# A change to a kernel

A Trainium2 kernel in raw Bass. Each change is traced through the code before it is run; then its result is given, and at the end why.

## The inputs

From the reference program:

~~~python
D_MODEL = 1024
BATCH = 1
SEQ = 1024
DEPTH = 1
DEC_BATCH = 8
DEC_SEQ = 4
PAST_LEN = 2048
PAGE_SIZE = 128
HEAD_DIM = 64
N_ATT_HEADS = 8
ATT_DIM = N_ATT_HEADS * HEAD_DIM
CONV_DIM = D_MODEL - ATT_DIM
CONV_WIDTH = 3
MIX_IN = 3 * ATT_DIM + 3 * CONV_DIM
SPLITS = (ATT_DIM, 2 * ATT_DIM, 3 * ATT_DIM, 3 * ATT_DIM + CONV_DIM, 3 * ATT_DIM + 2 * CONV_DIM)
DILATED_PATTERNS = ((128, 1), (512, 4), (2048, 16))
ATT_WINDOW_MAX = 2048
Q_BLOCK = 128
N_BUCKETS = 32
MAX_DISTANCE = 2048
N_GROUPS = 4
EXPERTS_PER_GROUP = 8
N_EXPERTS = N_GROUPS * EXPERTS_PER_GROUP
TOP_K = 2
D_EXPERT = 256
D_PLE = 256
EPS = 1e-6
NEG = -1e30
kernel_name = "hybrid_dilated_attn_shortconv_hmoe_step"
_drawn_inputs = setup_inputs
def setup_inputs(seed: int = 0) -> dict:
    key = jax.random.key(seed)
    ks = jax.random.split(key, 26)
    f32 = jnp.float32
    w_buf = min(ATT_WINDOW_MAX, PAST_LEN)
    def nrm(k, shape, scale):
        return scale * jax.random.normal(k, shape, f32)
    def gain(k, shape):
        return 1.0 + 0.1 * jax.random.normal(k, shape, f32)
    return {
        "x_prompt": nrm(ks[0], (BATCH, SEQ, D_MODEL), 1.0),
        "x_sample": nrm(ks[1], (DEC_BATCH, DEC_SEQ, D_MODEL), 1.0),
        "cache_k": nrm(ks[2], (DEPTH, DEC_BATCH, w_buf, N_ATT_HEADS, HEAD_DIM), 1.0),
        "cache_v": nrm(ks[3], (DEPTH, DEC_BATCH, w_buf, N_ATT_HEADS, HEAD_DIM), 1.0),
        "state_conv": nrm(ks[4], (DEPTH, DEC_BATCH, CONV_WIDTH - 1, CONV_DIM), 1.0),
        "p_prompt": nrm(ks[5], (DEPTH, BATCH, SEQ, D_PLE), 1.0),
        "p_sample": nrm(ks[6], (DEPTH, DEC_BATCH, DEC_SEQ, D_PLE), 1.0),
        "rel_bias": nrm(ks[7], (N_BUCKETS, N_ATT_HEADS), 0.5),
        "g_mix": gain(ks[8], (DEPTH, D_MODEL)),
        "w_in": nrm(ks[9], (DEPTH, D_MODEL, MIX_IN), D_MODEL ** -0.5),
        "q_gain": gain(ks[10], (DEPTH, HEAD_DIM)),
        "k_gain": gain(ks[11], (DEPTH, HEAD_DIM)),
        "conv_w": nrm(ks[12], (DEPTH, CONV_WIDTH, CONV_DIM), CONV_WIDTH ** -0.5),
        "g_out_att": gain(ks[13], (DEPTH, ATT_DIM)),
        "g_out_conv": gain(ks[14], (DEPTH, CONV_DIM)),
        "w_out": nrm(ks[15], (DEPTH, D_MODEL, D_MODEL), D_MODEL ** -0.5),
        "g_ffn": gain(ks[16], (DEPTH, D_MODEL)),
        "w_router_group": nrm(ks[17], (DEPTH, D_MODEL, N_GROUPS), D_MODEL ** -0.5),
        "w_router_expert": nrm(ks[18], (DEPTH, D_MODEL, N_EXPERTS), D_MODEL ** -0.5),
        "w_gate": nrm(ks[19], (DEPTH, N_EXPERTS, D_MODEL, D_EXPERT), D_MODEL ** -0.5),
        "w_up": nrm(ks[20], (DEPTH, N_EXPERTS, D_MODEL, D_EXPERT), D_MODEL ** -0.5),
        "w_down": nrm(ks[21], (DEPTH, N_EXPERTS, D_EXPERT, D_MODEL), D_EXPERT ** -0.5),
        "g_ple": gain(ks[22], (DEPTH, D_MODEL)),
        "w_ple_gate": nrm(ks[23], (DEPTH, D_MODEL, D_MODEL), D_MODEL ** -0.5),
        "w_ple_proj": nrm(ks[24], (DEPTH, D_PLE, D_MODEL), D_PLE ** -0.5),
    }
def setup_inputs(seed=0):
    import zlib
    import numpy as np
    out = dict(_drawn_inputs(seed))
    spreads = {}
    factors = {'g_ple': 4.103}
    for name, (base, spread) in spreads.items():
        noise = np.random.default_rng([zlib.crc32(name.encode()), seed]).standard_normal(out[name].shape)
        drawn = base * np.exp(spread * noise) if base else spread * noise
        out[name] = __import__('jax').numpy.asarray(drawn.astype(out[name].dtype))
    for name, factor in factors.items():
        out[name] = (out[name] * factor).astype(out[name].dtype)
    return out
~~~

## The kernel

This version passes the check below. Parts that the changes do not touch are left out, as marked.

~~~python
import math
from contextlib import ExitStack
import numpy as np
import concourse.bass as bass
from concourse import mybir
F32 = mybir.dt.float32
I32 = mybir.dt.int32
BF16 = mybir.dt.bfloat16
ALU = mybir.AluOpType
ACT = mybir.ActivationFunctionType
AX = mybir.AxisListType
P = 128
D = 1024
SEQ = 1024
NB, NT = 8, 4
SAMP = NB * NT
PT = SEQ // P
TILES = PT + 1
TOK = SEQ + SAMP
H, DH = 8, 64
AD = H * DH
CD = D - AD
MIX = 3 * AD + 3 * CD
# ... lines 24 to 26 left out
NG = 4
# ... lines 28 to 52 left out
def constants():
# ... lines 54 to 80 left out
    c["c_mask"] = (r[:, None] % H == np.arange(AD)[None, :] // DH).astype(np.float32)
# ... lines 82 to 97 left out
T = TILES
USES = ((TILES + 1) // 2, TILES // 2)
ORDER = [u for i in range(PT // 2) for u in ((0, PT - 1 - i), (1, i), (1, PT - 1 - i), (0, i))]
def tp_uses(n):
    return sum(-(-(i + 1) // 4) for _, i in ORDER[:n])
def fixed(t):
    return Tile(t, t % 2, t // 2, P if t < PT else SAMP)
# ... lines 105 to 113 left out
def rows_of(prompt, sample, a):
    return sample if a.rows == SAMP else prompt[bass.ds(a.t * P, P), :]
# ... lines 116 to 119 left out
def _build(nc, I, O, ctx):
    sem_cache = {}
    def S(name):
        if name not in sem_cache:
            sem_cache[name] = ctx.enter_context(nc.semaphore(name))
        return sem_cache[name]
# ... lines 126 to 131 left out
    def view(region, at, *dims):
        n = int(np.prod(dims))
        v = region[:, at:at + n]
        if len(dims) == 2:
            v = v.rearrange("p (a b) -> p a b", a=dims[0])
        if len(dims) == 3:
            v = v.rearrange("p (a b c) -> p a b c", a=dims[0], b=dims[1])
        return v
    ident = sb("ident", P)
# ... lines 141 to 149 left out
    gqk = sb("gqk", 2 * DH)
# ... lines 151 to 153 left out
    qts = view(sb("qts", NG * SAMP), 0, NG, SAMP)
    kts = view(sb("kts", NG * SAMP), 0, NG, SAMP)
    R1 = sb("R1", 26880)
    R2 = sb("R2", 12880)
    R3 = sb("R3", 4224)
    R4 = sb("R4", 6144)
    xT = view(R1, 0, DC, TOK)
    wA = view(R1, 8448, DC, 3 * AD)
    wB = [R1[:, 20736 + 3072 * s:20736 + 3072 * (s + 1)].rearrange("p (a b c) -> p a b c", a=DC, b=3) for s in range(2)]
    QT = view(R2, 0, NG, SEQ)
    KT = view(R2, 4096, NG, SEQ)
    V = view(R2, 8192, TILES, H, DH + 1)
    yT = view(R3, 0, CC, TOK)
    x_in = [view(R3, 1024 * s, D) for s in range(2)]
    qk_sq = view(R3, 2048, D)
    junk = R3[:, 3072:3072 + 512].bitcast(BF16)
    bp = R1[0:H, 20736:20736 + ZLEN]
    logp = R4[0:H, 1152:1152 + ZLEN]
    hotp = R4[0:NBUCKET, 2304:2304 + ZLEN]
    hots = R4[:, 3456:3456 + SK + 2 * SAMP]
    relp = R4[0:NBUCKET, 4416:4424]
    relbd = R4[:, 4424:4424 + P]
    st_in = R4[0:16, 4552:4552 + CD]
    xTs = [view(R4, 1024 * s, DC, P) for s in range(2)]
    qk = [view(R4, 2048 + 1024 * s, D) for s in range(2)]
    c_sb = view(R4, 0, TOK)
    u_p = view(R4, 1056, SEQ + 2)
    u_s = view(R4, 2082, NB, NT + 2)
    conv = view(R4, 2130, TOK)
    y_sq = view(R4, 3186, TOK)
    y_sum = view(R4, 4242, TOK)
    new_out = R4[0:18, 5298:5298 + CD]
    KV = [view(R1, 4096 * s, 2, 4, AD) for s in range(3)] + [view(R1, 15872, 2, 4, AD)]
    ktc = view(R1, 12288, NG, SK)
    Z = [view(R1, 15872 + 1024 * s, SEQ) for s in range(4)]
    qst = [view(R1, 19968 + 1024 * s, SEQ) for s in range(2)]
    kst = [view(R1, 12288 + 1024 * s, SEQ) for s in range(2)]
    att = view(R1, 22016, TILES, AD)
    Eb = [view(R4, 1024 * s, SEQ) for s in range(2)]
    PTb = [view(R4, 2048 + 1024 * s, PT, P) for s in range(2)]
    Es = view(R4, 0, SKN)
# ... lines 195 to 203 stand in the diff
    w_rt = view(R1, 10240, DC, RG)
    x_re = [view(R1, 10528 + 1024 * s, D) for s in range(2)]
    m_st = [view(R1, 12576 + 1024 * s, D) for s in range(2)]
    mT = [view(R1, 14624 + 1024 * s, DC, P) for s in range(2)]
    at_st = [view(R1, 16672 + 512 * s, AD) for s in range(2)]
    y_st = [view(R1, 17696 + 512 * s, CC, P) for s in range(2)]
    atT = [view(R1, 18720 + 512 * s, CC, P) for s in range(2)]
    junkE = R1[:, 19744:19744 + 512].bitcast(BF16)
    h = view(R2, 0, TILES, D)
    scratch_at = [18432]
    def scratch(*dims):
        at = scratch_at[0]
        scratch_at[0] += int(np.prod(dims))
        assert scratch_at[0] <= 26624
        return view(R1, at, *dims)
    r_ms, r_h1, r_h2, r_t, r_tot, r_rank, r_a = (scratch(T, NE) for _ in range(7))
    r_cum = scratch(T + 1, NE)
    r_big = scratch(NE, NTH - 1)
    r_ov = scratch(4, NE)
    r_bb = scratch(NOV, NE)
    r_be = scratch(NOV)
    r_hg, r_hg2, r_ge = (scratch(T, GROUPS) for _ in range(3))
    r_c10 = scratch(T, NTH - 1)
    r_mg, r_ig, r_m1, r_i1, r_m2, r_i2, r_rk, r_bs, r_c, r_s, r_z, r_x, r_gw, r_e2 = (scratch(T) for _ in range(14))
    pos_i = sb("pos_i", 2 * TILES, I32)
    code = sb("code", 4 * TILES, I32)
    blk = sb("blk", NOV)
    ov_e = sb("ov_e", NOV, I32)
    small_i = sb("small_i", 4, I32)
    lg = sb("lg", TILES * RG)[:, :].rearrange("p (t c) -> p t c", t=TILES)
    SLOTS = [R4[:, 0:6144]] + [R1[:, 6144 * s:6144 * (s + 1)] for s in range(3)]
    wg = [s[:, 0:2048].rearrange("p (c f) -> p c f", c=DC) for s in SLOTS]
    wu = [s[:, 2048:4096].rearrange("p (c f) -> p c f", c=DC) for s in SLOTS]
    wd = [s[:, 4096:6144].rearrange("p (c f) -> p c f", c=2) for s in SLOTS]
    xg = [R3[0:CAP, 1024 * s:1024 * (s + 1)] for s in range(2)]
    xgT = [view(R3, 2048 + DC * CAP * s, DC, CAP) for s in range(2)]
    hT = [view(bias_s, 2 * CAP * s, 2, CAP) for s in range(2)]
    yo = [R2[0:CAP, 10240 + 1024 * s:10240 + 1024 * (s + 1)] for s in range(2)]
    sg = [view(R2, 12288 + 2 * CAP * s, 2, CAP) for s in range(2)]
    lists = sb("lists", 2 * NBLK, I32)
    idx_c = sb("idx_c", 4, I32)
    w_pg = view(R1, 18432, DC, D)
    w_pp = view(R1, 0, 2, D)
    y0 = [view(R1, 2048 + 1024 * s, D) for s in range(2)]
    y1 = [view(R1, 4096 + 1024 * s, D) for s in range(2)]
    h2 = [view(R1, 6144 + 1024 * s, D) for s in range(2)]
    hn = [view(R1, 8192 + 1024 * s, D) for s in range(2)]
    hnT = [view(R1, 10240 + 1024 * s, DC, P) for s in range(2)]
    gs = [view(R1, 12288 + 1024 * s, D) for s in range(2)]
    ot = [view(R1, 14336 + 1024 * s, D) for s in range(2)]
    p_in = [view(R1, 16384 + 256 * s, PLE) for s in range(2)]
    pT = [view(R1, 16896 + 256 * s, 2, P) for s in range(2)]
    junkH = R1[:, 17408:17408 + 512].bitcast(BF16)
# ... lines 257 to 259 left out
    nmax, den, rden = small[:, 54:56], small[:, 56:72], small[:, 72:88]
# ... lines 261 to 266 left out
    bank = [ctx.enter_context(nc.psum_tensor(f"pair{i}", [P, 1024], F32)) for i in range(4)]
    bk = [bank[i // 2][:, 512 * (i % 2):512 * (i % 2) + 512] for i in range(8)]
# ... lines 269 to 279 left out
    def _(sp):
        def const(dst, src):
            sp.dma_start(dst, src).then_inc(S("const_in"), 16)
        const(ident[:, :], I["c_ident"])
# ... lines 284 to 301 left out
        const(gqk[:, 0:DH], I["q_gain"][0:1, :].broadcast_to([P, DH]))
# ... lines 303 to 308 left out
        sp.dma_start(gqk[:, DH:2 * DH], I["k_gain"][0:1, :].broadcast_to([P, DH])).then_inc(S("relbd_in"), 16)
        load_x(fixed(1))
        for part in range(3):
            sp.dma_start(wA[:, :, AD * part:AD * part + AD],
                         w_in_r[:, :, AD * part:AD * part + AD]).then_inc(S(f"wA_in{part}"), 16)
# ... lines 314 to 320 left out
        def load_z(hd, s):
            sp.dma_start(Z[s], bass.AP(brev.tensor, ZLEN * hd, [[1, P], [1, SEQ]])).then_inc(S(f"att_in{s}"), 16)
        for s in range(4):
            load_z(s, s)
        for pair in range(2):
            sp.wait_ge(S("scored"), 16 * (pair + 1))
            for s in (2 * pair, 2 * pair + 1):
# ... lines 328 to 331 left out
        const(mask, I["c_mask"])
        const(sel, I["c_sel"])
        for g in range(2):
            for kind in range(2):
                for bb in range(4):
# ... lines 337 to 348 left out
                    sp.dma_start(KV[bb][0:FAR, 1, :, :].rearrange("p a d -> p (a d)"),
                                 src[0:16 * FAR, :].rearrange("(p a) d -> p (a d)", a=16)[:, 0:NT * AD]).then_inc(S(f"att_in{bb}"), 16)
# ... lines 351 to 383 left out
        with sp.If(over > 0):
            for s in range(4):
                load_expert(sp.value_load(ov_e[0:1, s:s + 1], min_val=0, max_val=NE - 1), s)
            with sp.Fori(1, NOV // 4) as i:
                for s in range(4):
                    sp.wait_ge(S("y_full"), 2 * NE + 8 * i + 2 * s - 6)
                    load_expert(sp.value_load(ov_e[0:1, bass.ds(4 * i + s, 1)], min_val=0, max_val=NE - 1), s)
# ... lines 391 to 397 left out
        def load_h(a):
# ... lines 399 to 401 left out
            lo = y_dram[SEQ:TOK, :] if a.rows == SAMP else y_dram[bass.ds(a.t * P, P), :]
            hi = y_dram[TOK + SEQ:2 * TOK, :] if a.rows == SAMP else y_dram[TOK:2 * TOK, :][bass.ds(a.t * P, P), :]
# ... lines 404 to 410 left out
    def _(pool):
        pool.memset(relbd, 0.0).then_inc(S("relbd_zero"), 1)
        pool.memset(eps, EPS).then_inc(S("ones_set"), 1)
        pool.memset(V[:, :, :, DH:DH + 1], 1.0).then_inc(S("ones_set"), 1)
# ... lines 415 to 420 left out
        def xt_copy(a):
            pool.wait_ge(S("xT_done"), 2 * a.t + 2)
            pool.tensor_copy(xT[:, :, bass.ds(a.t * P, a.rows)], xTs[a.u][:, :, 0:a.rows]).then_inc(S("xT_kept"), 1)
        def store_kv(a):
# ... lines 425 to 427 left out
            pool.dma_start(kd, qk[a.u][0:a.rows, AD:2 * AD]).then_inc(S(f"out{a.u}"), 16)
            pool.wait_ge(S("prj_free"), 3 * a.t + 3)
            pool.dma_start(vd.rearrange("r (h d) -> r h d", h=H), V[0:a.rows, a.t, :, 0:DH]).then_inc(S("v_out"), 16)
# ... lines 431 to 445 left out
        def copies(a):
# ... lines 447 to 449 left out
            pool.tensor_copy(at_st[a.u][0:a.rows, :], att[0:a.rows, a.t, :]).then_inc(S("at_copied"), 1)
            pool.tensor_tensor(y_st[a.u][:, :, 0:a.rows], yT[:, :, bass.ds(a.t * P, a.rows)],
                               gconv[:, :].unsqueeze(2).broadcast_to([P, CC, a.rows]), ALU.mult).then_inc(S("y_copied"), 1)
        def store_m(a):
            pool.wait_ge(S("m_done"), a.t + 1)
            pool.dma_start(m_dram[SEQ:TOK, :] if a.rows == SAMP else m_dram[bass.ds(a.t * P, P), :],
# ... lines 456 to 467 left out
        for k in range(2):
            pool.wait_ge(S("pos_done"), k + 1)
            for t in range(TILES):
                n = P if t < PT else SAMP
                pool.indirect_dma_start(out=list_dram, out_offset=bass.IndirectOffsetOnAxis(ap=pos_i[0:n, TILES * k + t:TILES * k + t + 1], axis=0),
# ... lines 473 to 480 left out
        def gather(n, u):
            if not (isinstance(n, int) and n < 2):
                pool.wait_ge(S("rowsT_full"), 2 * n - 2)
            pool.tensor_copy(idx_c[0:CAP, u:u + 1], lists[0:CAP, bass.ds(2 * n, 1)]).then_inc(S("src_idx"), 1)
            pool.wait_ge(S("src_idx"), n + 1)
            waits_end(pool, S("pool_seen"))
            pool.indirect_dma_start(out=xg[u], out_offset=None, in_=m_dram,
                                    in_offset=bass.IndirectOffsetOnAxis(ap=idx_c[0:CAP, u:u + 1], axis=0),
                                    bounds_check=TOK - 1, oob_is_err=False).then_inc(S(f"rows_in{u}"), 16)
        def scatter(n, u, k):
            if not (isinstance(n, int) and n < 2):
                pool.wait_ge(S(f"rows_out{u}"), 16 * k)
            pool.tensor_copy(idx_c[0:CAP, 2 + u:3 + u], lists[0:CAP, bass.ds(2 * n + 1, 1)]).then_inc(S("dst_idx"), 1)
# ... lines 494 to 496 left out
            pool.indirect_dma_start(out=y_dram, out_offset=bass.IndirectOffsetOnAxis(ap=idx_c[0:CAP, 2 + u:3 + u], axis=0),
# ... lines 498 to 527 left out
    def _(act):
# ... lines 529 to 543 left out
        def evac_qkv(a):
# ... lines 545 to 549 left out
            act.activation(qk[a.u][0:n, 0:AD], bk[4][0:n, :], ACT.Copy).then_inc(S("prj_free"), 1)
            act.wait_ge(S("prj_full"), 3 * a.t + 2)
            act.activation(qk[a.u][0:n, AD:2 * AD], bk[5][0:n, :], ACT.Copy).then_inc(S("prj_free"), 1)
            act.wait_ge(S("prj_full"), 3 * a.t + 3)
            act.activation(V[0:n, a.t, :, 0:DH], bk[6][0:n, :].rearrange("p (h d) -> p h d", h=H), ACT.Copy).then_inc(S("prj_free"), 1)
# ... lines 555 to 559 left out
            root(hd_r[0:n, :], hd_s[0:n, :], DH).then_inc(S("mean"), 1)
        def evac_qkT(a):
            n = a.rows
            act.wait_ge(S("qkT_full"), 2 * a.t + 1)
            dq = qts[:, :, :] if n == SAMP else QT[:, :, bass.ds(a.t * P, P)]
            dk = kts[:, :, :] if n == SAMP else KT[:, :, bass.ds(a.t * P, P)]
            src = bk[2].rearrange("p (g n) -> p g n", g=NG)
            if n == P:
                src = src[:, :, ::-1]
            act.activation(dq, src[:, :, 0:n], ACT.Copy).then_inc(S("qkT_free"), 1)
            act.wait_ge(S("qkT_full"), 2 * a.t + 2)
            act.activation(dk, bk[3].rearrange("p (g n) -> p g n", g=NG)[:, :, 0:n], ACT.Copy).then_inc(S("qkT_done"), 1)
        square_x(fixed(0))
        scale_x(fixed(0))
        def step(prev, cur, nxt):
            if nxt is not None:
                square_x(nxt)
                scale_x(nxt)
            evac_qkv(cur)
            if prev is not None:
                evac_qkT(prev)
        over_tiles(act, step)
        evac_qkT(fixed(8))
        for q in range(CC):
            for j, (lo, n) in enumerate(((0, 512), (512, 512), (SEQ, SAMP))):
                act.wait_ge(S("cC_full"), 3 * q + j + 1)
                if q >= 1 and j == 0:
                    act.wait_ge(S("u_done"), 3 * q)
                if q == 0 and j == 0:
                    act.wait_ge(S("xT_kept"), TILES)
                    act.wait_ge(S("prj_full"), 3 * TILES)
                act.activation(c_sb[:, lo:lo + n], bk[(3 * q + j) % 2][:, 0:n], ACT.Copy).then_inc(S("cC_done"), 1)
            act.wait_ge(S("y_done"), 3 * (q + 1))
            if q >= 1:
                act.wait_ge(S("y_sum"), q)
            act.activation(y_sq, yT[:, q, :], ACT.Square).then_inc(S("y_sq"), 1)
        act.wait_ge(S("ssc"), 3)
        root(rc, ssc, CD).then_inc(S("ssc"), 1)
        with act.Fori(0, 2) as it:
            for pp in range(2):
                def exp(n):
                    hh, i = ORDER[n]
                    act.wait_ge(S("scored"), 32 * it + 16 * pp + n + 1)
                    w = P * (i + 1)
                    act.activation(Eb[n % 2][:, 0:w], Eb[n % 2][:, 0:w], ACT.Exp, bias=nmax[:, n % 2:n % 2 + 1],
                                   scale=-1.0).then_inc(S("exp_done"), 1)
# ... lines 606 to 612 stand in the diff
                        act.activation(PTb[n % 2][:, j0:j0 + m, :],
                                       bk[4 + t_use[0] % 2].rearrange("p (a b) -> p a b", b=P)[:, 0:m, ::-1],
                                       ACT.Copy).then_inc(S("tp_free"), 1)
                        t_use[0] += 1
                exp(0)
                exp(1)
                for n in range(16):
                    evac_pt(n)
                    if n + 2 < 16:
                        exp(n + 2)
        with act.Fori(0, 2) as g:
            for bb in range(4):
                for gg in range(NG):
                    act.wait_ge(S("kn_full"), 16 * g + 4 * bb + gg + 1)
                    if gg == 0:
                        act.wait_ge(S("ss_done"), 4 * g + bb)
                    act.activation(ktc[:, gg, 0:NEAR], bk[2 + gg % 2], ACT.Copy).then_inc(S("kn_free"), 1)
            act.wait_ge(S("ss_scored"), g + 1)
            act.activation(Es, Es, ACT.Exp, bias=nms, scale=-1.0, accum_out=dens).then_inc(S("ss_exp"), 1)
            act.wait_ge(S("st_full"), 3 * g + 1)
            act.activation(PTs[:, 0:4, :].rearrange("p a b -> p (a b)"), bk[2], ACT.Copy).then_inc(S("st_done"), 1)
            act.wait_ge(S("st_full"), 3 * g + 2)
            act.activation(PTs[0:FAR, 4:8, :].rearrange("p a b -> p (a b)"), bk[3][0:FAR, :], ACT.Copy).then_inc(S("st_done"), 1)
            act.wait_ge(S("st_full"), 3 * g + 3)
            act.activation(PTs[0:SAMP, 8, :], bk[4][0:SAMP, 0:P], ACT.Copy).then_inc(S("st_done"), 1)
        def square_att(a):
            act.wait_ge(S("at_copied"), a.t + 1)
            if not a.first:
                act.wait_ge(S("ra_done"), a.t)
            act.activation(junkE[0:a.rows, 0:AD], at_st[a.u][0:a.rows, :], ACT.Square,
                           accum_out=ssa[0:a.rows, a.u:a.u + 1]).then_inc(S("ss"), 1)
            act.wait_ge(S("ss"), a.t + T + 1)
            root(msa[0:a.rows, a.u:a.u + 1], ssa[0:a.rows, a.u:a.u + 1], AD).then_inc(S("ms"), 1)
        def square_h(a):
            act.wait_ge(S("h_done"), 2 * a.t + 2)
            act.activation(junkE[0:a.rows, :], h[0:a.rows, a.t, :], ACT.Square,
                           accum_out=ssh[0:a.rows, a.u:a.u + 1]).then_inc(S("ssh"), 1)
            act.wait_ge(S("ssh"), a.t + 1)
            root(msh[0:a.rows, a.u:a.u + 1], ssh[0:a.rows, a.u:a.u + 1], D).then_inc(S("mean"), 1)
        def evac_mT(a):
            n = a.rows
# ... lines 654 to 722 left out
    def _(dve):
# ... lines 724 to 736 left out
        dve.tensor_scalar(gqk[:, 0:DH], gqk[:, 0:DH], DH ** -0.5, None, ALU.mult).then_inc(S("gq_done"), 1)
        def rstd(a):
            n, u = a.rows, a.u
            dve.wait_ge(S("ms"), a.t + 1)
            dve.reciprocal(rs_x[0:n, u:u + 1], ms_x[0:n, u:u + 1]).then_inc(S("rs_done"), 1)
# ... lines 742 to 752 left out
        def qk_norm(a):
            n, u = a.rows, a.u
            dve.wait_ge(S("qk_sq"), a.t + 1)
            dve.tensor_reduce(hd_s[0:n, :], qk_sq[0:n, :].rearrange("p (h d) -> p h d", d=DH), AX.X, ALU.add).then_inc(S("hd_sum"), 1)
            dve.wait_ge(S("mean"), a.t + 1)
            dve.reciprocal(hd_q[0:n, :], hd_r[0:n, :]).then_inc(S("rstd"), 1)
            dve.wait_ge(S("rstd"), a.t + 1)
            v = qk[u][0:n, :].rearrange("p (h d) -> p h d", d=DH)
            dve.tensor_tensor(v, v, hd_q[0:n, :].unsqueeze(2).broadcast_to([n, 2 * H, DH]), ALU.mult).then_inc(S("scaled"), 1)
            dve.wait_ge(S("scaled"), a.t + 1)
            w = qk[u][0:n, :].rearrange("p (s h d) -> p s h d", s=2, d=DH)
            dve.tensor_tensor(w, w, gqk[0:n, :].rearrange("p (s d) -> p s d", s=2).unsqueeze(2).broadcast_to([n, 2, H, DH]),
# ... lines 765 to 786 left out
                dve.wait_ge(S("cC_done"), 3 * q + j + 1)
                src = bk[2 + (3 * q + j) % 2]
                if j < 2:
                    dve.tensor_tensor(u_p[:, 2 + lo:2 + lo + n], src, c_sb[:, lo:lo + n], ALU.mult).then_inc(S("u_done"), 1)
                else:
                    dve.tensor_tensor(u_s[:, :, 2:NT + 2], src[:, 0:SAMP].rearrange("p (b t) -> p b t", t=NT),
                                      c_sb[:, SEQ:TOK].rearrange("p (b t) -> p b t", t=NT), ALU.mult).then_inc(S("u_done"), 1)
            dve.wait_ge(S("u_done"), 3 * q + 3)
            dve.wait_ge(S("us_pad"), q + 1)
            dve.tensor_copy(u_new[:, 18 * q:18 * q + 2], u_p[:, SEQ:SEQ + 2]).then_inc(S("unew"), 1)
            dve.tensor_copy(u_new[:, 18 * q + 2:18 * q + 18].rearrange("p (b j) -> p b j", j=2),
                            u_s[:, :, NT:NT + 2]).then_inc(S("unew"), 1)
            cs = conv[:, SEQ:TOK].rearrange("p (b t) -> p b t", t=NT)
            for j in range(3):
                w = wj[:, j, q:q + 1]
                if j == 0:
                    dve.tensor_scalar(conv[:, 0:SEQ], u_p[:, 0:SEQ], w, None, ALU.mult).then_inc(S("conv"), 1)
                    dve.tensor_scalar(cs, u_s[:, :, 0:NT], w, None, ALU.mult).then_inc(S("conv"), 1)
                else:
                    dve.wait_ge(S("conv"), 6 * q + 2 * j)
                    dve.scalar_tensor_tensor(conv[:, 0:SEQ], u_p[:, j:j + SEQ], w, conv[:, 0:SEQ], ALU.mult, ALU.add).then_inc(S("conv"), 1)
                    dve.scalar_tensor_tensor(cs, u_s[:, :, j:j + NT], w, cs, ALU.mult, ALU.add).then_inc(S("conv"), 1)
            dve.wait_ge(S("conv"), 6 * q + 6)
            if q == 0:
                dve.wait_ge(S("hd_sum"), TILES)
            for j, (lo, n) in enumerate(((0, 512), (512, 512), (SEQ, SAMP))):
                dve.wait_ge(S("cB_full"), 3 * q + j + 1)
                dve.tensor_tensor(yT[:, q, lo:lo + n], bk[4 + j][:, 0:n], conv[:, lo:lo + n], ALU.mult).then_inc(S("y_done"), 1)
            dve.wait_ge(S("y_sq"), q + 1)
            if q == 0:
                dve.tensor_copy(y_sum, y_sq).then_inc(S("y_sum"), 1)
            else:
                dve.wait_ge(S("y_sum"), q)
                dve.tensor_tensor(y_sum, y_sum, y_sq, ALU.add).then_inc(S("y_sum"), 1)
        dve.wait_ge(S("new_full"), 1)
        dve.tensor_copy(new_out, bk[0][0:18, :]).then_inc(S("new_done"), 1)
        dve.wait_ge(S("ssc_full"), 1)
        dve.memset(ssc, 1.0).then_inc(S("ssc"), 1)
        dve.wait_ge(S("ssc"), 1)
        dve.tensor_copy(ssc[:, 0:PT], bk[7][:, 0:PT]).then_inc(S("ssc"), 1)
        dve.tensor_copy(ssc[0:SAMP, PT:TILES], bk[7][0:SAMP, PT:TILES]).then_inc(S("ssc"), 1)
# ... lines 828 to 838 stand in the diff
                    if n < 2:
                        dve.wait_ge(S(f"att_in{2 * pp + hh}"), 16 * (it + 1))
                    dve.wait_ge(S("s_full"), base + n + 1)
                    dve.wait_ge(S("tp_full"), 24 * (2 * it + pp) + (tp_uses(n - 1) if n >= 2 else 0))
# ... lines 843 to 854 stand in the diff
                for n in range(16):
# ... lines 856 to 862 stand in the diff
        dve.memset(att[0:SAMP, PT, :], 0.0).then_inc(S("qbd_zero"), 1)
        dve.wait_ge(S("qbd_zero"), 2)
        dve.wait_ge(S("const_in"), 16 * (NCONST + 2))
        with dve.Fori(0, 2) as g:
            dve.wait_ge(S("ss_done"), 4 * g)
            for hd in range(H):
                gg, lo = hd // 2, 64 * (hd % 2)
                dve.tensor_copy(qbd[lo:lo + 64, :, gg, :, hd],
                                qts[lo:lo + 64, gg, bass.ds(16 * g, 16)].rearrange("p (b t) -> p b t", t=NT)).then_inc(S("qbd"), 1)
            dve.tensor_copy(sel_st, sel[:, g, :]).then_inc(S("qbd"), 1)
            dve.tensor_copy(bias_s[:, SK:SKN], bias_new[:, bass.ds(SAMP * g, SAMP)]).then_inc(S("qbd"), 1)
            for bb in range(4):
                for gg in range(NG):
                    dve.wait_ge(S("kf_full"), 16 * g + 4 * bb + gg + 1)
                    if gg == 0:
                        dve.wait_ge(S("ss_done"), 4 * g + bb)
                    dve.tensor_copy(ktc[:, gg, NEAR:SK], bk[4 + gg % 2][:, 0:NT * FAR]).then_inc(S("kf_free"), 1)
            dve.wait_ge(S("ss_done"), 4 * g + 4)
            dve.wait_ge(S("qbd"), 10 * g + 10)
            waits_end(dve, S("dve_seen"))
            dve.tensor_tensor_reduce(Es, bank[0][:, 0:SKN], bias_s[:, :], -1.0, 3e38, ALU.add, ALU.min, nms).then_inc(S("ss_scored"), 1)
            dve.wait_ge(S("ss_exp"), g + 1)
            dve.reciprocal(rdens, dens).then_inc(S("rdens"), 1)
            dve.wait_ge(S("rdens"), g + 1)
            dve.wait_ge(S("so_full"), 4 * g + 4)
            dve.scalar_tensor_tensor(masked, bk[6], rdens, mask, ALU.mult, ALU.mult).then_inc(S("masked"), 1)
            dve.wait_ge(S("sum_full"), g + 1)
            dve.tensor_tensor(att[0:SAMP, PT, :], bk[7][0:SAMP, :], att[0:SAMP, PT, :], ALU.add).then_inc(S("sample_done"), 1)
            dve.wait_ge(S("sample_done"), g + 1)
        def ra_of(a):
            n, u = a.rows, a.u
            dve.wait_ge(S("ms"), a.t + T + 1)
            dve.reciprocal(ra[0:n, u:u + 1], msa[0:n, u:u + 1]).then_inc(S("ra_done"), 1)
        def evac_atT(a):
            n = a.rows
            dve.wait_ge(S("atT_full"), a.t + 1)
            dve.tensor_tensor(atT[a.u][:, :, 0:n], bk[4].rearrange("p (g n) -> p g n", g=CC)[:, :, 0:n],
                              gatt[:, :].unsqueeze(2).broadcast_to([P, CC, n]), ALU.mult).then_inc(S("atT_done"), 1)
        def residual(a):
            n, u = a.rows, a.u
            dve.wait_ge(S(f"in{u}"), 16 * (a.k + 1 + USES[u]))
# ... lines 904 to 909 left out
            for j in range(2):
# ... lines 911 to 913 left out
                dve.scalar_tensor_tensor(h[0:n, a.t, c], bk[2 + j][0:n, :], rc[0:n, bass.ds(a.t, 1)], x_re[u][0:n, c],
                                         ALU.mult, ALU.add).then_inc(S("h_done"), 1)
        def make_m(a):
            n, u = a.rows, a.u
            dve.wait_ge(S("mean"), a.t + T + 1)
            dve.reciprocal(rsh[0:n, u:u + 1], msh[0:n, u:u + 1]).then_inc(S("rstd"), 1)
# ... lines 920 to 956 left out
        def first_max(val, width, mx, hot, idx):
            then(dve.tensor_reduce(mx, val, AX.X, ALU.max))
            then(dve.tensor_tensor(hot, val, bc(mx, width), ALU.is_equal))
            it = iota[:, 0:width].unsqueeze(1).broadcast_to([P, T, width])
            then(dve.tensor_scalar(hot, hot, -100.0, 100.0, ALU.mult, ALU.add))
            then(dve.tensor_tensor(hot, hot, it, ALU.add))
            then(dve.tensor_reduce(idx, hot, AX.X, ALU.min))
            then(dve.tensor_tensor(hot, it, bc(idx, width), ALU.is_equal))
# ... lines 965 to 978 left out
        for hot in (r_h1, r_h2):
            then(dve.tensor_scalar(hot[:, PT, :], hot[:, PT, :], misc[:, 63:64], None, ALU.mult))
# ... lines 981 to 1030 left out
        then(dve.reciprocal(w12[:, 0, :], r_gw))
# ... lines 1032 to 1059 left out
        def combine(a):
# ... lines 1061 to 1064 left out
            dve.scalar_tensor_tensor(h2[u][0:n, :], y0[u][0:n, :], w12[0:n, 0, bass.ds(a.t, 1)], h[0:n, a.t, :],
                                     ALU.mult, ALU.add).then_inc(S("scaled"), 1)
            dve.wait_ge(S("scaled"), a.t + T + 1)
            dve.scalar_tensor_tensor(h2[u][0:n, :], y1[u][0:n, :], w12[0:n, 1, bass.ds(a.t, 1)], h2[u][0:n, :],
                                     ALU.mult, ALU.add).then_inc(S("h2_done"), 1)
            dve.wait_ge(S("ms"), a.t + 2 * T + 1)
            dve.reciprocal(rsf[0:n, u:u + 1], msf[0:n, u:u + 1]).then_inc(S("rstd"), 1)
# ... lines 1072 to 1093 left out
    def _(pe):
        mm = pe.matmul
        pe.wait_ge(S("const_in"), 16 * NCONST)
        pe.wait_ge(S("relbd_in"), 16 * 5)
        for j in range(3):
            mm(bk[4 + j][0:H, 0:384], relp, hotp[:, 384 * j:384 * j + 384], start=True, stop=True).then_inc(S("bias_full"), 1)
        mm(bk[2], relbd, hots[:, 0:512], start=True, stop=True).then_inc(S("bias_full"), 1)
        mm(bk[3][:, 0:SK + 2 * SAMP - 512], relbd, hots[:, 512:SK + 2 * SAMP], start=True, stop=True).then_inc(S("bias_full"), 1)
        for q in range(CC):
            last = pe.transpose(bk[7][:, 16 * q:16 * q + 16], st_in[:, P * q:P * q + P], ident[0:16, 0:16])
        last.then_inc(S("bias_full"), 1)
        def trans_x(a):
# ... lines 1106 to 1109 left out
            for j in range(2):
                for c in range(4 * j, 4 * j + 4):
                    last = pe.transpose(bk[j][:, P * (c % 4):P * (c % 4) + n], x_in[a.u][0:n, c:D:DC], ident[0:n, 0:n])
                last.then_inc(S("xT_full"), 1)
        def project(a, part):
# ... lines 1115 to 1117 left out
            for s in (part,):
# ... lines 1119 to 1122 left out
                for c in range(DC):
                    last = mm(bk[4 + s][0:n, :], xTs[a.u][:, c, 0:n], wA[:, c, AD * s:AD * s + AD],
                              start=(c == 0), stop=(c == DC - 1))
                last.then_inc(S("prj_full"), 1)
        def trans_qk(a):
# ... lines 1128 to 1131 left out
            for g in range(NG):
                last = pe.transpose(bk[2][:, P * g:P * g + n], qk[a.u][0:n, P * g:P * g + P], ident[0:n, 0:n])
# ... lines 1134 to 1136 left out
            for g in range(NG):
                last = pe.transpose(bk[3][:, P * g:P * g + n], qk[a.u][0:n, AD + P * g:AD + P * g + P], ident[0:n, 0:n])
# ... lines 1139 to 1148 left out
                trans_qk(prev)
        over_tiles(pe, step)
        trans_qk(fixed(8))
        pe.wait_ge(S("ones_set"), 3)
        pe.wait_ge(S("xT_kept"), TILES)
        pe.wait_ge(S("xT_done"), 2 * TILES)
        pe.wait_ge(S("qkT_done"), TILES)
        pe.wait_ge(S("prj_free"), 3 * TILES)
        for q in range(CC):
            pe.wait_ge(S(f"wB_in{q % 2}"), 16 * (q // 2 + 1))
            for j, (lo, n) in enumerate(((0, 512), (512, 512), (SEQ, SAMP))):
                use = 3 * q + j
                for which, full, b in ((2, "cC_full", use % 2), (0, "ch_full", 2 + use % 2), (1, "cB_full", 4 + j)):
                    if which == 2 and use >= 2:
                        pe.wait_ge(S("cC_done"), use - 1)
                    if which == 0 and use >= 2:
                        pe.wait_ge(S("u_done"), use - 1)
                    if which == 1 and q >= 1:
                        pe.wait_ge(S("y_done"), 3 * (q - 1) + j + 1)
                    for c in range(DC):
                        last = mm(bk[b][:, 0:n], wB[q % 2][:, c, which, :], xT[:, c, lo:lo + n], start=(c == 0), stop=(c == DC - 1))
                    last.then_inc(S(full), 1)
        pe.wait_ge(S("unew"), 2 * CC)
        pe.wait_ge(S("cC_done"), 3 * CC)
        for q in range(CC):
            last = pe.transpose(bk[0][0:18, P * q:P * q + P], u_new[:, 18 * q:18 * q + 18], ident[:, :])
        last.then_inc(S("new_full"), 1)
        pe.wait_ge(S("y_sum"), CC)
        for t in range(TILES):
            n = P if t < PT else SAMP
            last = mm(bk[7][0:n, t:t + 1], y_sum[:, P * t:P * t + n], ones[:, 0:1], start=True, stop=True)
        last.then_inc(S("ssc_full"), 1)
        pe.wait_ge(S("new_done"), 1)
        pe.wait_ge(S("ssc"), 3)
        pe.wait_ge(S("u_done"), 3 * CC)
        pe.wait_ge(S("y_done"), 3 * CC)
        with pe.Fori(0, 2) as it:
            for pp in range(2):
                base = 32 * it + 16 * pp
                t_use = [0]
                def score(n):
# ... lines 1190 to 1196 stand in the diff
                        last = mm(bank[n % 2][:, c0:c0 + m], qst[pp][lo:lo + 64, P * i:P * i + P],
                                  kst[pp][lo:lo + 64, c0:c0 + m], start=True, stop=True)
                    last.then_inc(S("s_full"), 1)
                def trans_p(n):
                    hh, i = ORDER[n]
                    pe.wait_ge(S("exp_done"), base + n + 1)
                    for j0 in range(0, i + 1, 4):
                        m = min(4, i + 1 - j0)
                        if t_use[0] >= 2:
                            pe.wait_ge(S("tp_free"), 48 * it + 24 * pp + t_use[0] - 1)
                        else:
                            pe.wait_ge(S("tp_free"), 48 * it + 24 * pp)
                        for j in range(m):
                            last = pe.transpose(bk[4 + t_use[0] % 2][:, P * j:P * j + P], Eb[n % 2][:, P * (j0 + j):P * (j0 + j) + P], ident[:, :])
                        last.then_inc(S("tp_full"), 1)
                        t_use[0] += 1
                    return t_use[0]
# ... lines 1214 to 1227 stand in the diff
                    uses = trans_p(n)
                    if n + 2 < 16:
# ... lines 1230 to 1237 stand in the diff
                pe.wait_ge(S(f"att_in{bb}"), 32 + 64 * g + 32)
                for gg in range(NG):
                    pe.wait_ge(S("kn_free"), 16 * g + 4 * bb + gg - 1) if (4 * bb + gg) >= 2 else pe.wait_ge(S("st_done"), 3 * g)
                    for r in range(4):
                        last = pe.transpose(bk[2 + gg % 2][:, P * r:P * r + P], KV[bb][:, 0, r, P * gg:P * gg + P], ident[:, :])
                    last.then_inc(S("kn_full"), 1)
                    if 4 * bb + gg >= 2:
                        pe.wait_ge(S("kf_free"), 16 * g + 4 * bb + gg - 1)
                    for r in range(NT):
                        last = pe.transpose(bk[4 + gg % 2][:, FAR * r:FAR * r + FAR], KV[bb][0:FAR, 1, r, P * gg:P * gg + P], ident[0:FAR, 0:FAR])
                    last.then_inc(S("kf_full"), 1)
                pe.wait_ge(S("kn_free"), 16 * g + 4 * bb + 4)
                pe.wait_ge(S("kf_free"), 16 * g + 4 * bb + 4)
                pe.wait_ge(S("qbd"), 10 * g + 10)
                pe.wait_ge(S("ss_scored"), g)
                rows = slice(32 * bb, 32 * bb + 32)
                for gg in range(NG):
                    mm(bk[0][rows, :], qbd[:, bb, gg, :, :].rearrange("p t h -> p (t h)"), ktc[:, gg, 0:NEAR],
                       start=(gg == 0), stop=(gg == NG - 1))
                for gg in range(NG):
                    last = mm(bk[1][rows, 0:SK - NEAR], qbd[:, bb, gg, :, :].rearrange("p t h -> p (t h)"), ktc[:, gg, NEAR:SK],
                              start=(gg == 0), stop=(gg == NG - 1))
                for gg in range(NG):
                    last = mm(bk[1][rows, SK - NEAR:SKN - NEAR], qbd[:, bb, gg, :, :].rearrange("p t h -> p (t h)"), kts[:, gg, :],
                              start=(gg == 0), stop=(gg == NG - 1))
                last.then_inc(S("ss_done"), 1)
            pe.wait_ge(S("ss_exp"), g + 1)
            for r in range(4):
                last = pe.transpose(bk[2][:, P * r:P * r + P], Es[:, P * r:P * r + P], ident[:, :])
            last.then_inc(S("st_full"), 1)
            for r in range(4):
                last = pe.transpose(bk[3][0:FAR, P * r:P * r + P], Es[:, NEAR + FAR * r:NEAR + FAR * r + FAR], ident[:, :])
            last.then_inc(S("st_full"), 1)
            pe.transpose(bk[4][0:SAMP, 0:P], Es[:, SK:SKN], ident[:, :]).then_inc(S("st_full"), 1)
            pe.wait_ge(S("st_done"), 3 * g + 3)
            pe.wait_ge(S("masked"), g)
            for bb in range(4):
                pe.wait_ge(S(f"att_in{bb}"), 32 + 64 * g + 64)
                rows = slice(32 * bb, 32 * bb + 32)
                for r in range(4):
                    mm(bk[6][rows, :], PTs[:, r, rows], KV[bb][:, 0, r, :], start=(r == 0), stop=False)
                for r in range(NT):
                    mm(bk[6][rows, :], PTs[0:FAR, 4 + r, rows], KV[bb][0:FAR, 1, r, :], start=False, stop=False)
                last = mm(bk[6][rows, :].rearrange("p (h d) -> p h d", h=H), PTs[0:SAMP, 8, rows], V[0:SAMP, PT, :, 0:DH], start=False, stop=True)
# ... lines 1282 to 1284 left out
            mm(bk[7][0:SAMP, :], sel_st, masked, start=True, stop=True).then_inc(S("sum_full"), 1)
        def trans_att(a):
# ... lines 1287 to 1290 left out
            for q in range(CC):
                last = pe.transpose(bk[4][:, P * q:P * q + n], at_st[a.u][0:n, P * q:P * q + P], ident[0:n, 0:n])
            last.then_inc(S("atT_full"), 1)
        def out_att(a):
            n = a.rows
            pe.wait_ge(S("atT_done"), a.t + 1)
            for j in range(2):
                if not a.first:
                    pe.wait_ge(S("hA_done"), 2 * a.t + j - 1)
                for q in range(CC):
                    last = mm(bk[j][0:n, :], atT[a.u][:, q, 0:n], w_out[:, q, 512 * j:512 * j + 512], start=(q == 0), stop=(q == CC - 1))
                last.then_inc(S("oA_full"), 1)
        def out_conv(a):
            n = a.rows
            pe.wait_ge(S("y_copied"), a.t + 1)
            for j in range(2):
                if not a.first:
                    pe.wait_ge(S("h_done"), 2 * a.t + j - 1)
                for q in range(CC):
                    last = mm(bk[2 + j][0:n, :], y_st[a.u][:, q, 0:n], w_out[:, CC + q, 512 * j:512 * j + 512], start=(q == 0), stop=(q == CC - 1))
                last.then_inc(S("oC_full"), 1)
        def router(a):
            n = a.rows
            pe.wait_ge(S("m_done"), a.t + 1)
            for j in range(2):
                for c in range(4 * j, 4 * j + 4):
                    last = pe.transpose(bk[5 + j][:, P * (c % 4):P * (c % 4) + n], m_st[a.u][0:n, c:D:DC], ident[0:n, 0:n])
                last.then_inc(S("xT_full"), 1)
        def logits(a):
# ... lines 1320 to 1323 left out
            for c in range(DC):
                last = mm(bk[7][0:n, 0:RG], mT[a.u][:, c, 0:n], w_rt[:, c, :], start=(c == 0), stop=(c == DC - 1))
# ... lines 1326 to 1344 left out
        mm(bk[0][:, 0:TILES * NE], ones[:, :], av, start=True, stop=True).then_inc(S("rank_full"), 1)
        mm(bk[1][:, 0:TILES * NE], tri[:, :], av, start=True, stop=True).then_inc(S("rank_full"), 1)
        pe.wait_ge(S("routed"), 1)
        def trans_rows(n, u, k):
            pe.wait_ge(S(f"rows_in{u}"), 16 * (k + 1))
            for j in range(2):
                for c in range(4 * j, 4 * j + 4):
                    last = pe.transpose(bk[j][:, CAP * (c % 4):CAP * (c % 4) + CAP], xg[u][:, c:D:DC], ident[0:CAP, 0:CAP])
                last.then_inc(S("rowsT_full"), 1)
        def up(n, u, s, k4):
            pe.wait_ge(S("rowsT_done"), 2 * n + 2)
            pe.wait_ge(S(f"w_in{s}"), 48 * (k4 + 1))
            for w, side in ((wg[s], 0), (wu[s], 1)):
                for j in range(2):
                    for c in range(DC):
                        last = mm(bk[2 + u][:, CAP * (2 * side + j):CAP * (2 * side + j) + CAP], w[:, c, j:FE:2], xgT[u][:, c, :],
                                  start=(c == 0), stop=(c == DC - 1))
            last.then_inc(S("gu_full"), 1)
        def down(n, u, s):
            pe.wait_ge(S("hidden"), n + 1)
            for j in range(2):
                if not (isinstance(n, int) and n < 2):
                    pe.wait_ge(S("rows_done"), 2 * n - 3 + j)
                for q in range(2):
                    last = mm(bk[4 + 2 * u + j][0:CAP, :], hT[u][:, q, :], wd[s][:, q, 512 * j:512 * j + 512], start=(q == 0), stop=(q == 1))
# ... lines 1370 to 1399 left out
        def trans_h(a):
# ... lines 1401 to 1404 left out
            for q in range(2):
                last = pe.transpose(bk[6][:, P * q:P * q + n], p_in[a.u][0:n, q:PLE:2], ident[0:n, 0:n])
            last.then_inc(S("pT_full"), 1)
            pe.wait_ge(S("hn_done"), a.t + 1)
            for j in range(2):
                if not a.first:
                    pe.wait_ge(S("mT_done"), 2 * (a.t + T) + j - 1)
                for c in range(4 * j, 4 * j + 4):
                    last = pe.transpose(bk[j][:, P * (c % 4):P * (c % 4) + n], hn[a.u][0:n, c:D:DC], ident[0:n, 0:n])
                last.then_inc(S("xT_full"), 1)
        def gates(a):
            n = a.rows
            pe.wait_ge(S("pT_done"), a.t + 1)
            for j in range(2):
                if not a.first:
                    pe.wait_ge(S("ple_done"), 2 * a.t + j - 1)
                for q in range(2):
                    last = mm(bk[4 + j][0:n, :], pT[a.u][:, q, 0:n], w_pp[:, q, 512 * j:512 * j + 512], start=(q == 0), stop=(q == 1))
                last.then_inc(S("pp_full"), 1)
            pe.wait_ge(S("mT_done"), 2 * (a.t + T) + 2)
            for j in range(2):
                if not a.first:
                    pe.wait_ge(S("gate_done"), 2 * a.t + j - 1)
                for c in range(DC):
                    last = mm(bk[2 + j][0:n, :], hnT[a.u][:, c, 0:n], w_pg[:, c, 512 * j:512 * j + 512], start=(c == 0), stop=(c == DC - 1))
# ... lines 1430 to 1437 left out
OUTS = [(1, SEQ, D), (NB, NT, D), (1, 1, SEQ, H, DH), (1, 1, SEQ, H, DH), (1, 1, 2, CD),
        (1, NB, NT, H, DH), (1, NB, NT, H, DH), (1, NB, 2, CD)]
# ... lines 1440 to 1443 left out
    arrays, I = {}, {}
# ... lines 1445 to 1447 left out
        I[name] = nc.dram_tensor(f"in_{name}", a.shape, mybir.dt.from_np(a.dtype), kind="ExternalInput").ap()
# ... lines 1449 to 1456 left out
~~~

## The check

Each version is built for the chip and then run in the instruction-level simulator with its race detector on. The run must end, and the outputs must be finite and agree with the reference within bounds. A version can fail by a data race, a semaphore race, a deadlock, NaN or inf, wrong values, a read of memory that it has not written, or a refusal by the build. The simulator fills memory that was never written with NaN and refuses most reads of bytes that still belong to an earlier tile.

## Change 1, to the kernel above

~~~diff
--- before.py
+++ after.py
@@ -195,9 +195,11 @@
     PTs = view(R4, 2048, 9, P)
     qbd = R4[:, 4096:4096 + 512].rearrange("p (b g t h) -> p b g t h", b=4, g=NG, t=NT)
     masked = view(R4, 4608, AD)
-    mask = view(R4, 5120, AD)
-    sel = view(R4, 5632, 2, SAMP)
-    sel_st = view(R4, 5696, SAMP)
+    mask = view(R4, 5136, AD)
+    sel = view(R4, 5648, 2, SAMP)
+    sel_st = view(R4, 5712, SAMP)
+    vst = [view(r, at, PT, 2, DH + 1) for r, at in ((R1, 14336), (R4, 4096))]
+    OT = [R4[0:DH + 1, 5744 + P * s:5744 + P * (s + 1)] for s in range(2)]
     w_out = view(R1, 0, 2 * CC, D)
     gffn = view(R1, 8192, D)
     gple = view(R2, 9216, D)
@@ -606,7 +608,7 @@
                 t_use = [0]
                 def evac_pt(n):
                     hh, i = ORDER[n]
-                    act.wait_ge(S("o_full"), 32 * it + 16 * pp + (n - 1 if n >= 2 else 0))
+                    act.wait_ge(S("ot_full"), 32 * it + 16 * pp + (n - 1 if n >= 2 else 0))
                     for j0 in range(0, i + 1, 4):
                         m = min(4, i + 1 - j0)
                         act.wait_ge(S("tp_full"), 48 * it + 24 * pp + t_use[0] + 1)
@@ -828,11 +830,15 @@
         dve.wait_ge(S("ssc"), 4)
         dve.reciprocal(rc, rc).then_inc(S("ssc"), 1)
         dve.wait_ge(S("qkT_done"), TILES)
+        def take_pair(pair, pp):
+            dve.tensor_copy(qst[pp], QT[:, pair, :]).then_inc(S("qst"), 1)
+            dve.tensor_copy(kst[pp], KT[:, pair, :]).then_inc(S("qst"), 1)
+            dve.tensor_copy(vst[pp], V[:, 0:PT, bass.ds(2 * pair, 2), :]).then_inc(S("qst"), 1)
         with dve.Fori(0, 2) as it:
             for pp in range(2):
                 base = 32 * it + 16 * pp
-                dve.tensor_copy(qst[pp], QT[:, 2 * it + pp, :]).then_inc(S("qst"), 1)
-                dve.tensor_copy(kst[pp], KT[:, 2 * it + pp, :]).then_inc(S("qst"), 1)
+                if pp == 0:
+                    take_pair(2 * it, 0)
                 def bias(n):
                     hh, i = ORDER[n]
                     w = P * (i + 1)
@@ -843,12 +849,15 @@
                     waits_end(dve, S("dve_seen"))
                     dve.tensor_tensor_reduce(Eb[n % 2][:, 0:w], bank[n % 2][:, 0:w], Z[2 * pp + hh][:, SEQ - w:SEQ], -1.0, 3e38,
                                              ALU.add, ALU.min, nmax[:, n % 2:n % 2 + 1]).then_inc(S("scored"), 1)
+                def copy_ot(n):
+                    dve.wait_ge(S("ot_full"), base + n + 1)
+                    dve.tensor_copy(OT[n % 2], bk[6 + n % 2][0:DH + 1, 0:P]).then_inc(S("ot_copied"), 1)
                 def evac_o(n):
                     hh, i = ORDER[n]
                     dve.wait_ge(S("o_full"), base + n + 1)
-                    dve.reciprocal(rden[:, n:n + 1], bk[6 + n % 2][:, DH:DH + 1]).then_inc(S("rden"), 1)
+                    dve.reciprocal(rden[:, n:n + 1], bk[6 + n % 2][:, P + DH:P + DH + 1]).then_inc(S("rden"), 1)
                     dve.wait_ge(S("rden"), base + n + 1)
-                    dve.tensor_scalar(att[:, i, bass.ds((4 * it + 2 * pp + hh) * DH, DH)], bk[6 + n % 2][:, 0:DH],
+                    dve.tensor_scalar(att[:, i, bass.ds((4 * it + 2 * pp + hh) * DH, DH)], bk[6 + n % 2][:, P:P + DH],
                                       rden[:, n:n + 1], None, ALU.mult).then_inc(S("o_free"), 1)
                 bias(0)
                 bias(1)
@@ -856,7 +865,13 @@
                     if n + 2 < 16:
                         bias(n + 2)
                     if n >= 1:
-                        evac_o(n - 1)
+                        copy_ot(n - 1)
+                    if n >= 2:
+                        evac_o(n - 2)
+                    if n == 8 and pp == 0:
+                        take_pair(2 * it + 1, 1)
+                copy_ot(15)
+                evac_o(14)
                 evac_o(15)
         dve.wait_ge(S("o_full"), 64)
         dve.memset(qbd, 0.0).then_inc(S("qbd_zero"), 1)
@@ -1190,7 +1205,7 @@
                     hh, i = ORDER[n]
                     lo, w = 64 * hh, P * (i + 1)
                     if n == 0:
-                        pe.wait_ge(S("qst"), 4 * it + 2 * pp + 2)
+                        pe.wait_ge(S("qst"), 6 * it + 3 * pp + 3)
                     pe.wait_ge(S("scored"), base + (n - 1 if n >= 2 else 0))
                     for c0 in range(0, w, 512):
                         m = min(512, w - c0)
@@ -1214,14 +1229,15 @@
                 def weigh(n, uses):
                     hh, i = ORDER[n]
                     pe.wait_ge(S("tp_free"), 48 * it + 24 * pp + uses)
-                    if n >= 2:
-                        pe.wait_ge(S("o_free"), base + n - 1)
-                    else:
-                        pe.wait_ge(S("o_free"), base)
+                    pe.wait_ge(S("ot_copied"), base + (n - 1 if n >= 2 else 0))
                     for j in range(i + 1):
-                        last = mm(bk[6 + n % 2][:, 0:DH + 1], PTb[n % 2][:, j, :],
-                                  V[:, j, bass.ds(4 * it + 2 * pp + hh, 1), :].rearrange("p a d -> p (a d)"), start=(j == 0), stop=(j == i))
-                    last.then_inc(S("o_full"), 1)
+                        last = mm(bk[6 + n % 2][0:DH + 1, 0:P], vst[pp][:, j, hh, :], PTb[n % 2][:, j, :],
+                                  start=(j == 0), stop=(j == i))
+                    last.then_inc(S("ot_full"), 1)
+                def turn_o(n):
+                    pe.wait_ge(S("ot_copied"), base + n + 1)
+                    pe.wait_ge(S("o_free"), base + (n - 1 if n >= 2 else 0))
+                    pe.transpose(bk[6 + n % 2][:, P:P + DH + 1], OT[n % 2], ident[0:DH + 1, 0:DH + 1]).then_inc(S("o_full"), 1)
                 score(0)
                 score(1)
                 for n in range(16):
@@ -1230,8 +1246,12 @@
                         score(n + 2)
                     if n >= 1:
                         weigh(n - 1, last_uses)
+                    if n >= 2:
+                        turn_o(n - 2)
                     last_uses = uses
                 weigh(15, last_uses)
+                turn_o(14)
+                turn_o(15)
         pe.wait_ge(S("o_free"), 64)
         with pe.Fori(0, 2) as g:
             for bb in range(4):
~~~

### Trace

1. Hunks in order.
 - Layout: `mask` moves to R4 5136, `sel` to 5648, `sel_st` to 5712. New `vst` (R1 14336, R4 4096) and `OT` (R4 5744).
 - ACT: `evac_pt` waits on `ot_full` instead of `o_full`.
 - DVE: `take_pair` with three `qst` increments; `copy_ot` reads bk[6/7][0:65, 0:128]; `evac_o` reads columns 128:193. `evac_o` lags one more trip, and pair 1 is taken at n == 8.
 - PE: `qst` thresholds become 6/3/3. `weigh` writes [65,128] into bk[6/7] and waits `ot_copied`. `turn_o` transposes into columns 128:193 of the same bank.

2. Space. One `vst` is 8·2·65 = 1040 words. R1: `kst[1]` ends at 14336, `vst[0]` covers 14336..15376, and `Z` starts at 15872. R4: `PTb` ends at 4096, `vst[1]` covers 4096..5136, `mask` 5136..5648, `sel` 5648..5712, `sel_st` 5712..5744, `OT` 5744..6000. R4 holds 6144, so everything fits.

3. Do older tenants of those bytes still live?
 - `vst[0]` lies in the old `wA`. DVE has waited `qkT_done` TILES, which follows the projections.
 - `vst[1]` lies over `y_sq`/`y_sum` (3186..5298). PE's last read of `y_sum` is announced by `ssc_full`, which DVE waited on.
 - `OT[0]` covers 5744..5872 on rows 0..64, and `new_out` is `R4[0:18, 5298:5810]`. They share 5744..5810 on rows 0..17. The DMA that stores `new_out`, and the wait for its end, are in lines left out. Whether that wait precedes `copy_ot(0)` cannot be settled here.

4. Later tenants. `qbd` and `masked` overlay `vst[1]`; DVE zeroes `qbd` after `o_full` 64. The last `turn_o` follows every `weigh` on PE, and the TensorE page of the Trainium skill states that matmuls complete in program order. `ktc` overlays `vst[0]`, but PE waits `o_free` 64 before the transposes that feed it. Both are closed.

5. Operands. `vst[pp][:, j, hh, :]` is [128,65] stationary and `PTb` is [128,128] moving, so the output is [65,128]: the old product transposed. Row 64 carries the sum from the ones column. `turn_o` takes [65,128] with a 65×65 identity to [128,65], so the sum is at column P+DH. `evac_o` reads exactly there. The data are right.

6. Who fills the ones column before DVE copies V? Pool's `memset(V[...])` increments `ones_set`; PE waits `ones_set` 3 before `new_full`, and DVE waits `new_full`. ACT writes V before the `qkT_done` increments. Closed.

7. `qst` counts. Pass (0,0) waits 3, (0,1) waits 6, (1,0) waits 9, (1,1) waits 12. DVE supplies three at the pass start and three at n == 8. At it=1, `vst[1]` is rewritten after DVE has consumed `o_full` 32, so the old `weigh` reads are over.

8. `OT` reuse. `copy_ot(n)` waits `ot_full` base+n+1, from `weigh(n)` in PE trip n+1. `turn_o(n-2)`, the reader of `OT[n % 2]`, is issued in trip n. With n=5: turn_o(3) precedes weigh(5), so its read is complete. The order holds across passes too, since turn_o(14) precedes the next weigh(0).

9. Can the waits cycle? At n=5 PE does trans_p(5), score(7), weigh(4), turn_o(3). turn_o(3) needs `ot_copied` base+4 (DVE trip 4, after weigh(3)) and `o_free` base+2 (evac_o(1), DVE trip 3). DVE trip 5 needs score(7), trans_p(0..5), weigh(4) and turn_o(3), all in PE trip 5 or before. ACT's evac_pt(5) needs `ot_full` base+4, weigh(3) in PE trip 4. At the tail, DVE's copy_ot(15) needs weigh(15), evac_o(14) needs turn_o(14), and turn_o(15) needs `ot_copied` 16 and `o_free` 14. No cycle.

10. The bank. What keeps `weigh(n)` off bk[6+n%2] while DVE still reads the turned result of n-2 there? The removed lines waited `o_free` base+n-1, which is evac_o(n-2). The new line is `pe.wait_ge(S("ot_copied"), base + (n - 1 if n >= 2 else 0))`, which proves only copy_ot(n-2). The columns differ (0:128 against 128:193), but it is one 2 KiB bank, and partitions 0..64 are in both.

11. By hand with n=4, bank 6. PE trip 4 ends with turn_o(2), writing bk[6][:, 128:193] and raising `o_full` to base+3. DVE trip 4 then runs evac_o(2): the reciprocal, a wait, then the `tensor_scalar`, both reading bk[6]. PE trip 5 goes on: trans_p(5), score(7), then weigh(4), which writes bk[6][0:65, 0:128].

12. Could another PE wait imply evac_o(2)?
 - trans_p(5) needs `exp_done` 6, thus `scored` 6: bias(5), DVE trip 3.
 - score(7) waits `scored` base+6: bias(5) again.
 - weigh(4)'s `tp_free` comes from ACT's evac_pt(4), and trans_p(5)'s from evac_pt(5) at most. evac_pt(5) waits `ot_full` base+4, a PE event.
 - weigh(4) waits `ot_copied` base+3: copy_ot(2), DVE trip 3.
 
 evac_o(2) is in DVE trip 4, after bias(6) and copy_ot(3). None of these reaches it. The only `o_free` wait on PE inside the passes is in `turn_o`: turn_o(2) asks for base+1, evac_o(0). turn_o(4), which asks for evac_o(2), comes after weigh(4) and weigh(5). So weigh(4)'s write and evac_o(2)'s read are unordered.

13. The PSUM page of the Trainium skill says a TensorE write and a VectorE read in one bank and 32-partition quadrant collide even at disjoint columns, without arbitration. Quadrants 0 to 2 are shared here. The `start=True` clear touches bits, not data, so the values would otherwise survive. The same pair recurs for n = 2 to 15 in all four passes. At n = 0 of a pass, PE first needs bias(0) of that pass, which follows evac_o(15), so the boundary is ordered.

14. `turn_o(n)` against DVE: copy_ot(n) has finished and evac_o(n-2) is waited, so its bank is quiet. copy_ot(n) follows `ot_full`, and the next PE write there is turn_o(n), after `ot_copied`. Only the `weigh` side is open.

15. Weighing. Arithmetic, space, counts and progress hold. The met fault is `weigh(n)` writing the bank that `evac_o(n-2)` reads, after the `o_free` wait moved to `turn_o`. It is unordered in every pass. If bytes alone were compared, the version might pass, apart from the unseen `new_out` store, which would be a race as well. The forecast is a PSUM bank conflict.

Verdict before the run: it fails with a data race (chance of passing: 22 in 100).

### Result

The version failed with a data race.

~~~text
RaceCondition: Single-core race (core 0)
WRITE(R4) without proper synchronization with prior op READ(R4) that updates new_out to 16, but this WRITE only waited on new_out >= 0. The prior op is SDMA packets on SWDGE queue 0 (qPoolDynamic) engines 0,1 (#20 on engine 0).
Prior Instruction I-711 :  PL DMACopy wait:S[new_done]>=1 out=[dt.float32@out_4_set:[[512, 2], [1, 512]]] in=[dt.float32@R4_set+5298:[[6144, 2], [1, 512]]] queue=qPoolDynamic mode=Copy oob_is_err=True cce_op=AluOpType.bypass single_packet=False ant_dge_precooked=False  update:S[new_out]+=16
Current Instruction I-2705 : DVE TensorCopy wait:S[ot_full]>=R[DVE_tmp_2673] out=[dt.float32@R4_set+5744:[[6144, 65], [1, 128]]] in=[dt.float32@pair3_set:[[1024, 65], [1, 128]]]  update:S[ot_copied]++1
~~~

## Trying a fix

Step 3 found this overlap: `copy_ot(0)`, I-2705, writes R4+5744 while the `new_out` store, I-711, may still read R4+5298; it waits on no `new_out`. Moving `OT` past 5810 needs no wait. Steps 10 to 12 found the bank conflict; `weigh` needs `o_free` again.

~~~diff
--- before.py
+++ after.py
@@ -200,5 +200,5 @@
     sel_st = view(R4, 5712, SAMP)
     vst = [view(r, at, PT, 2, DH + 1) for r, at in ((R1, 14336), (R4, 4096))]
-    OT = [R4[0:DH + 1, 5744 + P * s:5744 + P * (s + 1)] for s in range(2)]
+    OT = [R4[0:DH + 1, 5888 + P * s:5888 + P * (s + 1)] for s in range(2)]
     w_out = view(R1, 0, 2 * CC, D)
     gffn = view(R1, 8192, D)
@@ -1231,4 +1231,5 @@
                     pe.wait_ge(S("tp_free"), 48 * it + 24 * pp + uses)
                     pe.wait_ge(S("ot_copied"), base + (n - 1 if n >= 2 else 0))
+                    pe.wait_ge(S("o_free"), base + (n - 1 if n >= 2 else 0))
                     for j in range(i + 1):
                         last = mm(bk[6 + n % 2][0:DH + 1, 0:P], vst[pp][:, j, hh, :], PTb[n % 2][:, j, :],
~~~

`OT` now covers 5888..6144, clear of `new_out` (ending at 5810) and `sel_st`, and ends exactly with R4. The restored wait puts `evac_o(n-2)` before `weigh(n)`. It cannot cycle: DVE trip n needs PE only up to `turn_o(n-2)` in PE trip n, before `weigh(n)` in trip n+1. The remaining risk is an ordering in left-out lines or a fault that the early stop hid; passing is likely. Chance of passing: 83 in 100.

The patched version passed the check.

The run confirms that the check passes with both hunks; the patched version was not run on a chip. Moving `OT` cures the reported race, since 5888..6144 misses `new_out`. The added `o_free` wait orders `weigh(n)` after `evac_o(n-2)`, giving up that overlap; no run tested either hunk alone. It makes the `ot_copied` wait in `weigh` redundant, as `copy_ot(n-2)` precedes `evac_o(n-2)` on DVE. The transposed product is kept.

## Why change 1 failed

A DMA may still be reading its source until its completion semaphore holds the full count; the DMA page of the Trainium skill gives that semaphore as the ordering that a kernel author has. `new_done` orders the store after DVE's fill, not the next DVE write after the store.

In the passing kernel the printed writes of the prompt attention in R4 end with `PTb` at 4096, below `new_out`. Its `mask`, `sel` and `sel_st`, written later, did cross it; what orders those writes after the store is in left-out lines. A chip could store wrong values in `out_4`; no run shows how often.

The trace in hindsight. Right outcome, wrong deciding cause. Step 3 computed the true overlap, 5744..5810 on rows 0..17, but left it open because the store lies in left-out lines; the message settles it.

Step 15 is false where it says "The met fault is `weigh(n)` writing the bank that `evac_o(n-2)` reads". It keeps the `new_out` store only as an exception, and that is the fault the run met.

The bank conflict of steps 10 to 13 recounts correctly: `weigh(4)` proves only `copy_ot(2)`. The message does not name it, and no run shows whether the check would have reported it. The PSUM page makes it harmful on a chip. The patched version lacks it, because `weigh(n)` again waits for `evac_o(n-2)` through `o_free`.

To carry over. When a change writes a new buffer over a staging buffer that a DMA reads, check that the writing engine, directly or through others, has waited for the completion semaphore of the DMA that reads the old contents.
